# A change to a kernel

A Trainium2 kernel in Tile. Each change is traced through the code before it is run; then its result is given, and at the end why.

## The inputs

From the reference program:

~~~python
D_MODEL = 1024
BATCH = 1
SEQ = 256
DEPTH = 2
HEAD_DIM = 64
ROPE_THETA = 10000.0
NORM_EPS = 1e-6
Q_BLOCK = 128
NEG_INF = -1e30
FORCE_SELECT = 1e9
NSA_HEADS = 8
NSA_KV_GROUPS = 2
NSA_HEADS_PER_GROUP = NSA_HEADS // NSA_KV_GROUPS
NSA_CMP_LEN = 32
NSA_CMP_STRIDE = 16
NSA_SEL_LEN = 64
NSA_SEL_TOPK = 16
NSA_WINDOW = 512
NSA_BRANCHES = 3
MOBA_HEADS = 8
MOBA_BLOCK = 256
MOBA_TOPK = 3
MEM_LEN = 256
MEM_HEADS = 4
RET_HEADS = 4
RET_QK_DIM = D_MODEL // RET_HEADS
RET_V_DIM = 2 * D_MODEL // RET_HEADS
RET_CHUNK = 128
NSA_Q_W = NSA_HEADS * HEAD_DIM
NSA_KV_W = NSA_KV_GROUPS * HEAD_DIM
MOBA_W = MOBA_HEADS * HEAD_DIM
MEM_W = MEM_HEADS * HEAD_DIM
RET_QK_W = RET_HEADS * RET_QK_DIM
RET_V_W = RET_HEADS * RET_V_DIM
EVEN_SPLITS = (NSA_Q_W, NSA_KV_W, NSA_KV_W, NSA_KV_W, NSA_KV_W, NSA_KV_W, NSA_KV_W,
               NSA_BRANCHES * NSA_HEADS, NSA_Q_W,
               MOBA_W, MOBA_W, MOBA_W, MOBA_W,
               MEM_W, MEM_W)
def setup_inputs(seed: int = 0) -> dict:
    key = jax.random.key(seed)
    ks = jax.random.split(key, 24)
    def nrm(k, shape, scale):
        return jax.random.normal(k, shape, jnp.float32) * scale
    def gain(k):
        return 1.0 + nrm(k, (D_MODEL,), 0.02)
    x = nrm(ks[0], (BATCH, SEQ, D_MODEL), 1.0)
    mem = nrm(ks[1], (BATCH, MEM_LEN, D_MODEL), 1.0)
    positions = jnp.broadcast_to(jnp.arange(SEQ, dtype=jnp.int32)[None, :], (BATCH, SEQ))
    cmp_in = NSA_CMP_LEN * HEAD_DIM
    return {
        'x': x,
        'mem': mem,
        'positions': positions,
        'l0_norm_g': gain(ks[2]),
        'l0_w_in': nrm(ks[3], (D_MODEL, EVEN_IN_W), D_MODEL ** -0.5),
        'l0_nsa_gate_b': nrm(ks[4], (NSA_BRANCHES * NSA_HEADS,), 0.1),
        'l0_cmp_pe_k': nrm(ks[5], (NSA_CMP_LEN, HEAD_DIM), 0.1),
        'l0_cmp_w1_k': nrm(ks[6], (NSA_CMP_LEN, HEAD_DIM, HEAD_DIM), cmp_in ** -0.5),
        'l0_cmp_w2_k': nrm(ks[7], (HEAD_DIM, HEAD_DIM), HEAD_DIM ** -0.5),
        'l0_cmp_pe_v': nrm(ks[8], (NSA_CMP_LEN, HEAD_DIM), 0.1),
        'l0_cmp_w1_v': nrm(ks[9], (NSA_CMP_LEN, HEAD_DIM, HEAD_DIM), cmp_in ** -0.5),
        'l0_cmp_w2_v': nrm(ks[10], (HEAD_DIM, HEAD_DIM), HEAD_DIM ** -0.5),
        'l0_w_mem_kv': nrm(ks[11], (D_MODEL, 2 * MEM_W), D_MODEL ** -0.5),
        'l0_w_out': nrm(ks[12], (EVEN_OUT_W, D_MODEL), EVEN_OUT_W ** -0.5),
        'l1_norm_g': gain(ks[13]),
        'l1_w_in': nrm(ks[14], (D_MODEL, ODD_IN_W), D_MODEL ** -0.5),
        'l1_w_mem_kv': nrm(ks[15], (D_MODEL, 2 * MEM_W), D_MODEL ** -0.5),
        'l1_w_out': nrm(ks[16], (ODD_OUT_W, D_MODEL), ODD_OUT_W ** -0.5),
        'mem_norm_g': gain(ks[17]),
        'final_norm_g': gain(ks[18]),
    }
def setup_inputs(seed=0):
    import zlib
    import numpy as np
    out = dict(_drawn_inputs(seed))
    spreads = {}
    factors = {'l0_norm_g': 8.0,
     'l0_nsa_gate_b': 8.0,
     'l0_cmp_pe_k': 8.0,
     'l0_cmp_pe_v': 4.818,
     'l1_norm_g': 2.733,
     'l1_w_mem_kv': 3.138,
     'mem_norm_g': 8.0,
     'final_norm_g': 2.912}
    for name, (base, spread) in spreads.items():
        noise = np.random.default_rng([zlib.crc32(name.encode()), seed]).standard_normal(out[name].shape)
        drawn = base * np.exp(spread * noise) if base else spread * noise
        out[name] = jnp.asarray(drawn.astype(out[name].dtype))
    for name, factor in factors.items():
        out[name] = (out[name] * factor).astype(out[name].dtype)
    return out
~~~

## The kernel

This version passes the check below.

~~~python
from contextlib import ExitStack
import numpy as np
import concourse.bass as bass
import concourse.tile as tile
from concourse import mybir
from concourse._compat import with_exitstack
F32 = mybir.dt.float32
F32R = mybir.dt.float32r
I32 = mybir.dt.int32
AF = mybir.ActivationFunctionType
ALU = mybir.AluOpType
AX = mybir.AxisListType
P = 128
T = 256
D = 1024
KT = 8
EPS = 1e-6
NV = 8
NS = 8
NRAW = 6
CUT = 256
BANKS = {"pj": 3, "tr": 1, "s": 2, "t": 1, "o": 1}
NEG = -1e30
MAGIC = 12582912.0
PI_LO = 3.1415925
C1 = 6.28125
C2 = 0.0019350051879882812
C3 = 2 * np.pi - C1 - C2
C_ID = 0
C_CAUSAL = 128
C_CMP = 512
C_TMASK = 542
C_FREQ = 544
C_RFREQ = 576
C_END = 577
V_G0 = 0
V_GM = 8
V_GATE = 16
V_PEK = 40
V_PEV = 72
V_END = 104
@with_exitstack
def trunk(
    ctx: ExitStack,
    tc: tile.TileContext,
    xT: bass.AP,
    memT: bass.AP,
    xtok: bass.AP,
    memtok: bass.AP,
    pos: bass.AP,
    posrow: bass.AP,
    vec: bass.AP,
    cst: bass.AP,
    decay: bass.AP,
    w1: bass.AP,
    w2: bass.AP,
    grow: bass.AP,
    w512: bass.AP,
    w280: bass.AP,
    wout: bass.AP,
    out: bass.AP,
):
    nc = tc.nc
    sb = ctx.enter_context(tc.tile_pool(name="sb", bufs=1))
    pp = ctx.enter_context(tc.tile_pool(name="pp", bufs=4, space=bass.MemoryType.PSUM))
    V, S, G, PE = nc.vector, nc.scalar, nc.gpsimd, nc.tensor
    count = [0]
    def tl(tag, shape, bufs=1, dt=F32):
        count[0] += 1
        return sb.tile(shape, dt, tag=tag, bufs=bufs, name=f"{tag}_{count[0]}")
    def bank(tag):
        count[0] += 1
        return pp.tile([P, 512], F32, tag=tag, bufs=BANKS[tag], name=f"{tag}_{count[0]}")
    def load(t, src):
        nc.sync.dma_start(t, src)
        return t
    def after(ins, *others):
        for other in others:
            tc.add_manual_dep(ins.ins, other.ins.name,
                              mybir.DependencyInfo(mybir.DependencyClass.Sync, mybir.DependencyReason.DATA), reason="pair")
    def side_by_side(todo, *others):
        for i, (out, lhs, rhs, start, stop, *shared) in enumerate(todo):
            ins = PE.matmul(out, lhs, rhs, start=start, stop=stop, skip_group_check=bool(shared))
            if i == 0:
                after(ins, *others)
            else:
                tc.keep_in_program_order(ins)
    def rsqrt(y, v, n):
        i1 = tl("rs_i", [P, 16], 2, I32)[:, :n]
        t = tl("rs_t", [P, 16], 2)[:, :n]
        V.tensor_scalar(i1, v.bitcast(I32), 1, None, op0=ALU.logical_shift_right)
        V.tensor_scalar(y.bitcast(I32), i1, -1.0, 1597463007.0, op0=ALU.mult, op1=ALU.add)
        for _ in range(3):
            V.tensor_tensor(t, y, y, ALU.mult)
            V.scalar_tensor_tensor(t, t, -0.5, v, op0=ALU.mult, op1=ALU.mult)
            V.scalar_tensor_tensor(y, t, 1.5, y, op0=ALU.add, op1=ALU.mult)
    def split(raw, cols, tag=None):
        hi = tl(tag or "whi", [P, 1024], NV if tag else 4, F32R)[:, :cols]
        lo = tl(tag or "wlo", [P, 1024], NV if tag else 4, F32R)[:, :cols]
        S.copy(hi, raw)
        V.tensor_tensor(lo, raw, hi.bitcast(F32), ALU.subtract)
        return hi, lo
    def units(src, idx, cols):
        for u in range(4):
            raw = ahead.pop(0) if ahead else load(tl("raw", [P, 1024], NRAW)[:, : 2 * cols], src[idx + u // 2][:, (u % 2) * 2 * cols : (u % 2 + 1) * 2 * cols])
            wh, wl = split(raw, 2 * cols)
            yield 2 * u, wh, wl
    def mm3(ps, lh, ll, rh, rl, start, stop, shared=False):
        PE.matmul(ps, lh, rh, start=start, stop=False, skip_group_check=shared)
        PE.matmul(ps, lh, rl, start=False, stop=False, skip_group_check=shared)
        PE.matmul(ps, ll, rh, start=False, stop=stop, skip_group_check=shared)
    def project(src, idx, lhs, cols=512, tag="pj"):
        hi, lo = lhs
        ps = [bank(tag) for _ in range(2)]
        for k0, wh, wl in units(src, idx, cols):
            for tok in range(2):
                for j in range(2):
                    kt = k0 + j
                    ts = slice(tok * P, (tok + 1) * P)
                    cs = slice(j * cols, (j + 1) * cols)
                    mm3(ps[tok][:, :cols], hi[:, kt, ts], lo[:, kt, ts], wh[:, cs], wl[:, cs], kt == 0, kt == KT - 1)
        return [p[:, :cols] for p in ps]
    def turned_unit(ps, lhs, wh, wl, kts, cts):
        hi, lo = lhs
        for ct in cts:
            for j, kt in enumerate(kts):
                c = slice(j * 512 + ct * P, j * 512 + ct * P + P)
                mm3(ps[ct // 2][:, (ct % 2) * T : (ct % 2 + 1) * T], wh[:, c], wl[:, c], hi[:, kt], lo[:, kt],
                    kt == 0 and ct % 2 == 0, kt == KT - 1, True)
    def project_turned(src, idx, lhs):
        ps = [bank("pj") for _ in range(2)]
        for kt, wh, wl in units(src, idx, 512):
            turned_unit(ps, lhs, wh, wl, (kt, kt + 1), range(4))
        return ps
    def project_rows(src, idx, lhs, cols=512):
        hi, lo = lhs
        ps = [bank("pj") for _ in range(2)]
        ws = list(units(src, idx, cols))
        for tok in range(2):
            ts = slice(tok * P, (tok + 1) * P)
            for k0, wh, wl in ws:
                for j in range(2):
                    cs = slice(j * cols, (j + 1) * cols)
                    mm3(ps[tok], hi[:, k0 + j, ts], lo[:, k0 + j, ts], wh[:, cs], wl[:, cs], k0 + j == 0, k0 + j == KT - 1)
        return ps
    def project_wide(src, idx, both):
        for half in range(2):
            ps = [bank("pj") for _ in range(2)]
            for u in range(2):
                raw = load(tl("raw", [P, 1024], NRAW),
                           src[idx + u].rearrange("p (k c) -> p k c", k=4)[:, :, half * 256 : half * 256 + 256])
                wh, wl = split(raw, 1024)
                for ct in range(2):
                    for j in range(4):
                        kt = 4 * u + j
                        c = slice(j * 256 + ct * P, j * 256 + ct * P + P)
                        PE.matmul(ps[ct], wh[:, c], both[:, :, kt], start=kt == 0, stop=False, skip_group_check=True)
                        PE.matmul(ps[ct][:, T:], wl[:, c], both[:, 0, kt], start=False, stop=kt == KT - 1,
                                  skip_group_check=True)
            e = tl("rot_a", [P, 512], 2).rearrange("p (k t) -> p k t", k=2)
            for ct in range(2):
                S.copy(e[:, ct], ps[ct][:, T:])
                V.tensor_tensor(e[:, ct], ps[ct][:, :T], e[:, ct], ALU.add)
            yield e
    def project_mem(src, idx, lhs):
        hi, lo = lhs
        ps = [bank("pj") for _ in range(2)]
        for k0, wh, wl in units(src, idx, 512):
            turned_unit(ps, lhs, wh, wl, (k0, k0 + 1), range(2))
            for tok in range(2):
                for j in range(2):
                    kt = k0 + j
                    ts = slice(tok * P, (tok + 1) * P)
                    c = slice(j * 512 + 256, j * 512 + 512)
                    mm3(ps[1][:, tok * T : (tok + 1) * T], hi[:, kt, ts], lo[:, kt, ts], wh[:, c], wl[:, c],
                        kt == 0 and tok == 0, kt == KT - 1, True)
        return ps
    def halves(src, idx, half):
        for u in range(2):
            raw = load(tl("raw", [P, 1024], NRAW),
                       src[idx + u].rearrange("p (k c) -> p k c", k=4)[:, :, half * 256 : half * 256 + 256])
            wh, wl = split(raw, 1024)
            for j in range(4):
                yield 4 * u + j, wh[:, j * 256 : (j + 1) * 256], wl[:, j * 256 : (j + 1) * 256]
    def project_half(src, idx, lhs, half):
        hi, lo = lhs
        ps = bank("pj")
        for kt, wh, wl in halves(src, idx, half):
            for i in range(2):
                c = slice(i * P, (i + 1) * P)
                out = ps[:, i * T : (i + 1) * T]
                if half == 0:
                    mm3(out, wh[:, c], wl[:, c], hi[:, kt], lo[:, kt], kt == 0 and i == 0, kt == KT - 1, True)
                else:
                    mm3(out, hi[:, kt, c], lo[:, kt, c], wh, wl, kt == 0 and i == 0, kt == KT - 1, True)
        return ps
    def spread(col, dst):
        b = bank("tr")
        for tok in range(2):
            PE.matmul(b[:, tok * P : (tok + 1) * P], col[:, tok : tok + 1].to_broadcast([P, P]), ident,
                      start=True, stop=True)
        V.tensor_copy(dst, b[:, :T])
    def transposes(blocks, tag="t"):
        b = bank(tag)
        for i, a in enumerate(blocks):
            PE.transpose(b[:, i * P : (i + 1) * P], a, ident)
        return b[:, : P * len(blocks)]
    def rotate(ps, cos, sin, heads, half):
        n = heads * 2 * half
        shp = [P, heads, 2, half]
        pv = ps.rearrange("p (h two d) -> p h two d", h=heads, two=2)
        a = tl("rot_a", [P, 512], 2)[:, :n]
        b = tl("rot_b", [P, 512])[:, :n]
        cb = cos.unsqueeze(1).unsqueeze(1).to_broadcast(shp)
        sbr = sin.unsqueeze(1).to_broadcast(shp)
        V.tensor_tensor(a.rearrange("p (h two d) -> p h two d", h=heads, two=2), pv, cb, ALU.mult)
        V.tensor_tensor(b.rearrange("p (h two d) -> p h two d", h=heads, two=2), pv[:, :, ::-1, :], sbr, ALU.mult)
        V.tensor_tensor(a, a, b, ALU.add)
        return a
    def gain_split(raw, g, hi, lo, k0, kts):
        for kt in kts:
            r = raw[:, kt - k0]
            if g is gain0 and kt == 0:
                V.tensor_scalar(hi[:, kt], r, g[:, kt : kt + 1], None, op0=ALU.mult)
            else:
                S.activation(hi[:, kt], r, AF.Copy, scale=g[:, kt : kt + 1])
            V.scalar_tensor_tensor(lo[:, kt], r, g[:, kt : kt + 1], hi[:, kt].bitcast(F32),
                                   op0=ALU.mult, op1=ALU.subtract)
    gain0 = tl("gain0", [P, KT])
    warm = tl("p", [P, 2, 512], 3)[:, 0]
    V.memset(warm, 0.0)
    vect = tl("vec", [P, V_END])
    cpak = tl("cst", [P, C_END])
    ident = cpak[:, C_ID : C_ID + P]
    xrow = [tl("v4", [P, D], NV) for _ in range(2)]
    posi = tl("pos", [P, 2], 1, I32)
    posr = tl("yf", [P, T], 2, I32)
    xb = tl("big", [P, 2, KT, T], 2, F32R)
    xh, xl = xb[:, 0], xb[:, 1]
    yn = tl("y", [P, 2, 4, T], 2, F32R)
    ym = tl("ym", [P, 2, 2, T], 1, F32R)
    seed = tl("pt", [P, 2, 512], 2)[:, 0, :1]
    V.memset(seed, 0.0)
    ps_n = [bank("pj") for _ in range(2)]
    xraw, wraw = [], []
    for q in range(4):
        if q % 2 == 0:
            xraw.append(tl("raw", [P, 1024], NRAW).rearrange("p (k t) -> p k t", k=4))
        wraw.append(tl("raw", [P, 1024], NRAW))
    with tc.manual_schedule(engines={mybir.EngineType.SP, mybir.EngineType.Activation}):
        nc.scalar.dma_start(gain0, vec[:, V_G0 : V_G0 + KT])
        load(xraw[0][:, 0:1], xT[:, 0:1])
        nc.scalar.dma_start(wraw[0][:, 0:256], w512[0][:, 0:256])
        load(wraw[0][:, 256:512], w512[0][:, 256:512])
        load(xraw[0][:, 1:2], xT[:, 1:2])
        load(wraw[0][:, 512:1024], w512[0][:, 512:1024])
        S.activation(seed, seed, AF.Sin)
        for q in range(1, 4):
            load(xraw[q // 2][:, 2 * (q % 2) : 2 * (q % 2) + 2], xT[:, 2 * q : 2 * q + 2])
            load(wraw[q], w512[q // 2][:, (q % 2) * 1024 : (q % 2 + 1) * 1024])
        load(vect, vec)
        load(cpak, cst)
        load(posi, pos)
        load(posr, posrow.to_broadcast([P, T]))
        ahead = [load(tl("raw", [P, 1024], NRAW), w512[2][:, u * 1024 : (u + 1) * 1024]) for u in range(2)]
        for tok in range(2):
            load(xrow[tok], xtok[:, tok])
    wb = bank("t")
    for _ in range(3):
        PE.matmul(wb[:, :256], warm[:, 0:P], warm[:, :256], start=True, stop=True)
    def first_columns(w, kt, c0, n):
        wh, wl = split(w, n)
        for a, x in ((wh, xh), (wh, xl), (wl, xh)):
            for ct in range(c0 // P, (c0 + n) // P):
                PE.matmul(ps_n[ct // 2][:, (ct % 2) * T : (ct % 2 + 1) * T], a[:, ct * P - c0 : ct * P - c0 + P], x[:, kt],
                          start=kt == 0 and ct % 2 == 0 and a is wh and x is xh, stop=False, skip_group_check=True)
    for kt in range(KT):
        w = wraw[kt // 2][:, (kt % 2) * 512 : (kt % 2 + 1) * 512]
        gain_split(xraw[kt // 4], gain0, xh, xl, 4 * (kt // 4), (kt,))
        if kt == 0:
            for c0 in (0, 256):
                first_columns(w[:, c0 : c0 + 256], 0, c0, 256)
        elif kt == 1:
            first_columns(w, 1, 0, 512)
        else:
            turned_unit(ps_n, (xh, xl), *split(w, 512), (kt,), range(4))
    rstd0 = tl("rstd0", [P, 2])
    rq0 = tl("rq0", [P, 2])
    rb0 = tl("rb", [P, T], 2)
    def row_scale(rows, rstd, width):
        ss = tl("ss", [P, 2], 2)
        for tok in range(2):
            S.activation(rows[tok], rows[tok], AF.Square, accum_out=ss[:, tok : tok + 1])
        V.tensor_scalar(ss, ss, 1.0 / width, EPS, op0=ALU.mult, op1=ALU.add)
        rsqrt(rstd, ss, 2)
    names = ["nz", "ksw", "nq", "e0", "m0", "mz", "mq", "mk", "mv", "e1", "m1",
             "rq0", "rk0", "rv0", "rz0", "rv1", "rz1", "rq1", "rk1", "rv2", "rz2", "rv3", "rz3"]
    W = {n: 2 * i for i, n in enumerate(names)}
    row_scale(xrow, rstd0, D)
    V.tensor_scalar(rq0, rstd0, 0.125, None, op0=ALU.mult)
    spread(rstd0, rb0)
    ang = tl("tmp2", [P, 512], 3)[:, :320]
    kk = tl("tmp2", [P, 512], 3)[:, :320]
    sn = tl("trig", [P, 320], 2)
    cs = tl("trig", [P, 320], 2)
    posf = tl("posf", [P, 2])
    V.tensor_copy(posf, posi)
    V.tensor_copy(kk[:, :T], posr)
    V.tensor_scalar(ang[:, 64:], kk[:, :T], cpak[:, C_RFREQ : C_RFREQ + 1], None, op0=ALU.mult)
    for tok in range(2):
        V.tensor_scalar(ang[:, 32 * tok : 32 * tok + 32], cpak[:, C_FREQ : C_FREQ + 32], posf[:, tok : tok + 1], None,
                        op0=ALU.mult)
    V.tensor_scalar(kk, ang, float(1 / (2 * np.pi)), MAGIC, op0=ALU.mult, op1=ALU.add)
    V.tensor_scalar(kk, kk, -MAGIC, None, op0=ALU.add)
    for c in (C1, C2, C3):
        V.scalar_tensor_tensor(ang, kk, -float(c), ang, op0=ALU.mult, op1=ALU.add)
    V.tensor_scalar(ang, ang, PI_LO, -PI_LO, op0=ALU.min, op1=ALU.max)
    S.activation(sn, ang, AF.Sin)
    S.activation(cs, ang, AF.Sin, scale=0.5)
    S.activation(cs, cs, AF.Square)
    S.activation(cs, cs, AF.Copy, scale=-2.0, bias=1.0)
    tabs = {}
    for name, rs in (("q", rq0), ("k", rstd0)):
        ct = tl("ct" + name, [P, 2, 32])
        st = tl("st" + name, [P, 2, 2, 32])
        for tok in range(2):
            r = rs[:, tok : tok + 1]
            V.tensor_scalar(ct[:, tok], cs[:, 32 * tok : 32 * tok + 32], r, None, op0=ALU.mult)
            V.tensor_scalar(st[:, tok, 0], sn[:, 32 * tok : 32 * tok + 32], r, -1.0, op0=ALU.mult, op1=ALU.mult)
            V.tensor_scalar(st[:, tok, 1], sn[:, 32 * tok : 32 * tok + 32], r, None, op0=ALU.mult)
        tabs[name] = (ct, st)
    def pair_of(ps):
        return ps.rearrange("p (k t) -> p k t", k=2) if len(ps.shape) == 2 else ps
    def gate_path(ps, rb, szT):
        z = tl("tmp2", [P, 512], 3).rearrange("p (k t) -> p k t", k=2)
        V.scalar_tensor_tensor(z, pair_of(ps), 0.5,
                               rb.unsqueeze(1).to_broadcast([P, 2, T]), op0=ALU.mult, op1=ALU.mult)
        S.activation(szT, z, AF.Tanh)
        V.scalar_tensor_tensor(szT, szT, 1.0, z, op0=ALU.add, op1=ALU.mult)
    def scaled(ps, rb, scale, dst):
        V.scalar_tensor_tensor(dst, pair_of(ps), scale,
                               rb.unsqueeze(1).to_broadcast([P, 2, T]), op0=ALU.mult, op1=ALU.mult)
    def pair_half(hh):
        return slice(64 * hh, 64 * hh + 64)
    szn = tl("v4", [P, 4, T], NV)
    for i in range(2):
        gate_path(ps_n[i], rb0, szn[:, 2 * i : 2 * i + 2])
    def rot_transpose(ps, name, done):
        for tok in range(2):
            r = rotate(ps[tok], tabs[name][0][:, tok], tabs[name][1][:, tok], 8, 32)
            b = transposes([r[:, i * P : (i + 1) * P] for i in range(4)], "tr")
            done(b.rearrange("p (k t) -> p k t", t=P), slice(tok * P, (tok + 1) * P))
    def heads(ps, name):
        dst = tl("v4", [P, 4, T], NV)
        rot_transpose(ps, name, lambda b, ts: S.copy(dst[:, :, ts], b))
        return dst
    SPAN = (slice(0, P), slice(P, 3 * P))
    WHOLE = (slice(0, T), slice(T, 2 * T))
    read = []
    def pair_scores(q, k, spans):
        s = [bank("s") for _ in range(2)]
        side_by_side([(s[hh][:, a], q[pair_half(hh), tok * P : tok * P + P], k[pair_half(hh), : a.stop - a.start], True, True)
                      for tok, a in enumerate(spans) for hh in range(2)], *read)
        read.clear()
        return [[s[hh][:, a] for a in spans] for hh in range(2)], s
    def causal_weights(ss, gate):
        p = tl("p", [P, 2, 512], 3)
        mx = tl("mx", [P, 2, 2], 3)
        sm = tl("sm", [P, 2, 2], 3)
        for hh in range(2):
            for tok, a in enumerate(SPAN):
                seen = V.tensor_tensor_reduce(p[:, hh, a], ss[hh][tok], cpak[:, C_CAUSAL + a.start : C_CAUSAL + a.stop],
                                              -1.0, 3e38, ALU.add, ALU.min, mx[:, hh, tok : tok + 1])
                S.activation(p[:, hh, a], p[:, hh, a], AF.Exp, bias=mx[:, hh, tok : tok + 1], scale=-1.0,
                             accum_out=sm[:, hh, tok : tok + 1])
        read.append(seen)
        pt = tl("pt", [P, 2, 512], 2)
        for hh in range(2):
            V.reciprocal(sm[:, hh], sm[:, hh])
            if gate is not None:
                V.tensor_tensor(sm[:, hh], sm[:, hh], gate[:, :, hh], ALU.mult)
            for tok, a in enumerate(SPAN):
                if 2 * hh + tok == (0 if gate is None else 3):
                    S.activation(p[:, hh, a], p[:, hh, a], AF.Copy, scale=sm[:, hh, tok : tok + 1])
                else:
                    V.tensor_scalar(p[:, hh, a], p[:, hh, a], sm[:, hh, tok : tok + 1], None, op0=ALU.mult)
            got = S.copy(pt[:, hh, :384], transposes([p[:, hh, i * P : (i + 1) * P] for i in range(3)]))
        return pt, got
    def causal_values(pt, v, o, first, last, shared=False):
        return [(o[hh * 64 : hh * 64 + 64, kt * P : T], v(hh, kt), pt[:, hh, kt * T : kt * P + T],
                 first and kt == 0, last and kt == 1, *[1] * shared) for kt in range(2) for hh in range(2)]
    def gated(o, szT, y, kt):
        yf = tl("yf", [P, T], 2)
        V.tensor_tensor(yf, o[:, :T], szT, ALU.mult)
        S.copy(y[:, 0, kt], yf)
        V.tensor_tensor(y[:, 1, kt], yf, y[:, 0, kt].bitcast(F32), ALU.subtract)
    def mem_keys(ps, rstd, rb, kT, v):
        scaled(ps[0], rb, 1.0, kT)
        for tok in range(2):
            S.activation(v[:, tok], ps[1][:, tok * T : (tok + 1) * T], AF.Copy, scale=rstd[:, tok : tok + 1])
    def mem_attention(eqT, kT, v, szT, y, together):
        for pr in range(2):
            if pr == 0 or not together:
                o = bank("o")
                todo, done = [], []
            p = tl("p", [P, 2, 512], 3)
            pt = tl("pt", [P, 2, 512], 2)
            mx = tl("mx", [P, 2, 2], 3)
            sm = tl("sm", [P, 2, 2], 3)
            _, ss = pair_scores(eqT[:, pr], kT[:, pr], WHOLE)
            for hh in range(2):
                s = ss[hh]
                V.tensor_reduce(mx[:, hh], s.rearrange("p (a k) -> p a k", a=2), AX.X, ALU.max, negate=True)
                for tok in range(2):
                    a = slice(tok * T, (tok + 1) * T)
                    seen = S.activation(p[:, hh, a], s[:, a], AF.Exp, bias=mx[:, hh, tok : tok + 1],
                                        accum_out=sm[:, hh, tok : tok + 1])
            read.append(seen)
            for hh in range(2):
                V.reciprocal(sm[:, hh], sm[:, hh])
                for tok in range(2):
                    a = slice(tok * T, (tok + 1) * T)
                    if 2 * hh + tok == 3:
                        S.activation(p[:, hh, a], p[:, hh, a], AF.Copy, scale=sm[:, hh, tok : tok + 1])
                    else:
                        V.tensor_scalar(p[:, hh, a], p[:, hh, a], sm[:, hh, tok : tok + 1], None, op0=ALU.mult)
                got = S.copy(pt[:, hh], transposes([p[:, hh, tok * T + kt * P : tok * T + (kt + 1) * P]
                                                    for kt in range(2) for tok in range(2)]))
            c = slice(pr * T, (pr + 1) * T) if together else slice(0, T)
            todo += [(o[hh * 64 : hh * 64 + 64, c], v[:, kt, (2 * pr + hh) * 64 : (2 * pr + hh + 1) * 64],
                      pt[:, hh, kt * T : (kt + 1) * T], kt == 0 and c.start == 0, kt == 1, *[1] * together) for kt in range(2) for hh in range(2)]
            done.append(got)
            if pr == 0 and together:
                continue
            side_by_side(todo, *done)
            for i in range(0 if together else pr, pr + 1):
                gated(o[:, i * T : (i + 1) * T] if together else o, szT[:, i], y, i)
    kS = vsw = nq = gates = kcBD = vcR = pcT = eqS = szm = mh = ml = rstdm = rbm = memk = memv = szb = mq = mk = mvt = yb = k1m = v1m = None
    def sparse_keys():
        nonlocal kS, vsw
        ps = project(w512, W["ksw"], (xh, xl), tag="s")
        kS = tl("s2", [P, 2, T], NS)
        vsw = tl("s2", [P, 2, T], NS)
        b = bank("tr")
        for tok in range(2):
            r = rotate(ps[tok][:, :256], tabs["k"][0][:, tok], tabs["k"][1][:, tok], 4, 32)
            for i in range(2):
                PE.transpose(b[:, i * T + tok * P : i * T + (tok + 1) * P], r[:, i * P : (i + 1) * P], ident)
            S.activation(vsw[:, tok], ps[tok][:, 256:], AF.Copy, scale=rstd0[:, tok : tok + 1])
        S.copy(kS, b.rearrange("p (k t) -> p k t", k=2))
    def sparse_queries():
        nonlocal nq
        nq = heads(project(w512, W["nq"], (xh, xl)), "q")
    def compress():
        nonlocal gates, kcBD, vcR
        ps = project(w280, 0, (xh, xl), 280)
        w1t = [load(tl("v4", [P, 16, 64], NV), w1[i]) for i in range(2)]
        w2t = tl("yf", [P, T], 2)[:, :P]
        for i in range(2):
            load(w2t[64 * i : 64 * i + 64], w2)
        gates = tl("gates", [P, 2, 24])
        b = bank("o")
        for tok in range(2):
            r = rotate(ps[tok][:, :128], tabs["k"][0][:, tok], tabs["k"][1][:, tok], 2, 32)
            vct = tl("yf", [P, T], 2)[:, :P]
            S.activation(vct, ps[tok][:, 128:256], AF.Copy, scale=rstd0[:, tok : tok + 1])
            PE.transpose(b[:, tok * P : (tok + 1) * P], r, ident)
            PE.transpose(b[:, T + tok * P : T + (tok + 1) * P], vct, ident)
            V.scalar_tensor_tensor(gates[:, tok], ps[tok][:, 256:280], rstd0[:, tok : tok + 1],
                                   vect[:, V_GATE : V_GATE + 24], op0=ALU.mult, op1=ALU.add)
        S.activation(gates, gates, AF.Exp, scale=-1.0)
        V.tensor_scalar(gates, gates, 1.0, None, op0=ALU.add)
        V.reciprocal(gates, gates)
        kcBD = tl("kcbd", [P, 30])
        G.memset(kcBD, 0.0)
        srep = tl("yf", [P, T], 2)[64:].rearrange("p (g a n) -> p g a n", g=2, a=4)
        G.memset(srep, 0.0)
        vcR = tl("vcr", [P, 2, 2, 64])
        G.memset(vcR, 0.0)
        blks = []
        for i in range(2):
            blk = tl("tmp2", [P, 512], 3)[:, :480].rearrange("p (a g n) -> p a g n", a=16, g=2)
            pe = vect[:, (V_PEK, V_PEV)[i] : (V_PEK, V_PEV)[i] + 32].rearrange("p (b l) -> p b l", b=2)
            for l2 in range(2):
                for g in range(2):
                    gs = slice(g * 64, (g + 1) * 64)
                    win = b[gs, i * T + l2 : i * T + T]
                    src = bass.AP(tensor=win.tensor, offset=win.offset, ap=[list(win.ap[0]), [2, 16], [16, 15]])
                    got = V.tensor_tensor(blk[l2 * 64 : (l2 + 1) * 64, :, g, :], src,
                                          pe[gs, l2].unsqueeze(2).to_broadcast([64, 16, 15]), ALU.add)
            blks.append(blk)
        hb = bank("s")
        side_by_side([(hb[64 * i : 64 * i + 64, :30], w1t[i][:, lp], blks[i][:, lp].rearrange("p g n -> p (g n)"),
                       lp == 0, lp == 15) for lp in range(16) for i in range(2)], got)
        h = tl("hid", [P, 30])
        S.activation(h, hb[:, :30], AF.Exp, scale=-1.0)
        V.tensor_scalar(h, h, 1.0, None, op0=ALU.add)
        V.reciprocal(h, h)
        V.tensor_tensor(h, hb[:, :30], h, ALU.mult)
        for g in range(2):
            V.tensor_copy(srep[:, g, :, :15], h[64:, g * 15 : (g + 1) * 15].unsqueeze(1).to_broadcast([64, 4, 15]))
        PE.matmul(hb[:64, 64:94], w2t[:64, 0:64], h[:64], start=True, stop=True)
        for g in range(2):
            PE.matmul(hb[:, 128 + g * 64 : 192 + g * 64], srep[:, g].rearrange("p a b -> p (a b)"),
                      w2t[64:, 64:128], start=True, stop=True)
        for g in range(2):
            S.copy(kcBD[g * 64 : (g + 1) * 64, g * 15 : (g + 1) * 15], hb[:64, 64 + g * 15 : 79 + g * 15])
        for a in range(4):
            rows = slice(32 * a, 32 * a + 15)
            S.copy(vcR[rows, a // 2, a % 2], hb[rows, 128 + 64 * (a % 2) : 192 + 64 * (a % 2)])
    def compressed_scores():
        nonlocal nq, gates, kcBD, pcT
        s = bank("s")
        for tok in range(2):
            for pr in range(4):
                c = (tok * 4 + pr) * 30
                PE.matmul(s[:, c : c + 30], nq[:, pr, tok * P : (tok + 1) * P], kcBD, start=True, stop=True)
        sc = tl("sc", [P, 2, 8, 15])
        V.tensor_tensor(sc, s[:, :240].rearrange("p (a h n) -> p a h n", a=2, h=8),
                        cpak[:, C_CMP : C_CMP + 30].rearrange("p (a n) -> p a n", a=2).unsqueeze(2)
                        .to_broadcast([P, 2, 8, 15]), ALU.add)
        mx = tl("cmx", [P, 2, 8])
        V.tensor_reduce(mx, sc, AX.X, ALU.max)
        V.tensor_tensor(sc, sc, mx.unsqueeze(3).to_broadcast([P, 2, 8, 15]), ALU.subtract)
        pc = tl("tmp2", [P, 512], 3).rearrange("p (a h n) -> p a h n", a=2, h=8)
        G.memset(pc, 0.0)
        S.activation(sc, sc, AF.Exp)
        V.tensor_reduce(mx, sc, AX.X, ALU.add)
        V.reciprocal(mx, mx)
        V.tensor_tensor(mx, mx, gates[:, :, 0:8], ALU.mult)
        V.tensor_tensor(mx, mx, cpak[:, C_TMASK : C_TMASK + 2].unsqueeze(2).to_broadcast([P, 2, 8]), ALU.mult)
        V.tensor_tensor(pc[:, :, :, :15], sc, mx.unsqueeze(3).to_broadcast([P, 2, 8, 15]), ALU.mult)
        pcT = tl("s2", [P, 2, T], NS)
        b = transposes([pc[:, tok, 4 * u : 4 * u + 4].rearrange("p h n -> p (h n)") for u in range(2) for tok in range(2)])
        S.copy(pcT.rearrange("p u t -> p (u t)"), b)
    def sparse_pair(pr):
        nonlocal kS, vsw, nq, gates, vcR, pcT
        o = bank("o")
        PE.matmul(o[:, :T], vcR[:, pr % 2].rearrange("p g f -> p (g f)"), pcT[:, pr // 2], start=True, stop=False)
        todo, done = [], []
        for br in (1, 2):
            pt, got = causal_weights(pair_scores(nq[:, pr], kS[:, br - 1], SPAN)[0],
                                     gates[:, :, br * 8 + 2 * pr : br * 8 + 2 * pr + 2])
            todo += causal_values(pt, lambda g, kt, br=br: vsw[:, kt, (br - 1) * P + g * 64 : (br - 1) * P + g * 64 + 64],
                                  o, False, br == 2)
            done.append(got)
        side_by_side(todo, *done)
        gated(o, szn[:, pr], yn, pr)
    def memory_queries():
        nonlocal eqS, szm
        eqS = tl("s2", [P, 2, T], NS)
        szm = tl("s2", [P, 2, T], NS)
        ps_e = project_turned(w512, W["e0"], (xh, xl))
        scaled(ps_e[0], rb0, 0.125, eqS)
        gate_path(ps_e[1], rb0, szm)
    def memory_rows():
        nonlocal mh, ml
        mb = tl("big", [P, 2, KT, T], 2, F32R)
        mh, ml = mb[:, 0], mb[:, 1]
        for q in range(2):
            mraw = load(tl("raw", [P, 1024], NRAW), memT[:, 4 * q : 4 * q + 4].rearrange("p k t -> p (k t)"))
            gain_split(mraw.rearrange("p (k t) -> p k t", k=4), vect[:, V_GM : V_GM + 8], mh, ml, 4 * q,
                       range(4 * q, 4 * q + 4))
    def memory_scale():
        nonlocal rstdm, rbm
        mrow = [load(tl("raw", [P, 1024], NRAW), memtok[:, tok]) for tok in range(2)]
        rstdm = tl("rstdm", [P, 2])
        row_scale(mrow, rstdm, D)
        rbm = tl("rbm", [P, T])
        spread(rstdm, rbm)
    def memory_keys():
        nonlocal mh, ml, rstdm, rbm, memk, memv
        memk = tl("s2", [P, 2, T], NS)
        memv = tl("s2", [P, 2, T], NS)
        mem_keys(project_mem(w512, W["m0"], (mh, ml)), rstdm, rbm, memk, memv)
    def memory_group():
        nonlocal eqS, szm, memk, memv
        mem_attention(eqS, memk, memv, szm, ym, False)
    def block_gates():
        nonlocal szb
        szb = tl("v4", [P, 4, T], NV)
        ps = project_turned(w512, W["mz"], (xh, xl))
        for i in range(2):
            gate_path(ps[i], rb0, szb[:, 2 * i : 2 * i + 2])
    def block_queries():
        nonlocal mq
        mq = heads(project(w512, W["mq"], (xh, xl)), "q")
    def block_keys():
        nonlocal mk
        mk = heads(project(w512, W["mk"], (xh, xl)), "k")
    def block_values():
        nonlocal mvt
        mvt = tl("v4", [P, 2, 512], NV)
        ps = project(w512, W["mv"], (xh, xl))
        for tok in range(2):
            S.activation(mvt[:, tok], ps[tok], AF.Copy, scale=rstd0[:, tok : tok + 1])
    def block_pairs(*prs):
        nonlocal szb, mq, mk, mvt, yb
        if prs[0] == 0:
            yb = tl("y", [P, 2, 4, T], 2, F32R)
        o = bank("o")
        todo, done = [], []
        for i, pr in enumerate(prs):
            pt, got = causal_weights(pair_scores(mq[:, pr], mk[:, pr], SPAN)[0], None)
            todo += causal_values(pt, lambda hh, kt, pr=pr: mvt[:, kt, (2 * pr + hh) * 64 : (2 * pr + hh) * 64 + 64],
                                  o[:, i * T : (i + 1) * T], i == 0, True, len(prs) > 1)
            done.append(got)
        side_by_side(todo, *done)
        for i, pr in enumerate(prs):
            gated(o[:, i * T : (i + 1) * T], szb[:, pr], yb, pr)
    def memory_keys1():
        nonlocal k1m
        k1m = tl("s2", [P, 2, T], NS)
        scaled(project_half(w512, W["m1"], (mh, ml), 0), rbm, 1.0, k1m)
    def memory_values1():
        nonlocal v1m
        v1m = tl("s2", [P, 2, T], NS)
        ps = project_half(w512, W["m1"], (mh, ml), 1)
        for tok in range(2):
            S.activation(v1m[:, tok], ps[:, tok * T : (tok + 1) * T], AF.Copy, scale=rstdm[:, tok : tok + 1])
    sparse_keys()
    sparse_queries()
    compress()
    memory_queries()
    compressed_scores()
    block_gates()
    block_keys()
    memory_rows()
    for pr in range(4):
        sparse_pair(pr)
    memory_scale()
    memory_keys()
    memory_group()
    block_queries()
    block_values()
    block_pairs(0)
    block_pairs(1)
    block_pairs(2)
    block_pairs(3)
    memory_keys1()
    def part(acc, tok, c0, n, y, k, wh, wl, start, stop):
        ts = slice(tok * P, (tok + 1) * P)
        mm3(acc[tok][c0 // 512][:, c0 % 512 : c0 % 512 + n], y[:, 0, k, ts], y[:, 1, k, ts], wh[:, c0 : c0 + n],
            wl[:, c0 : c0 + n], start, stop, tok == 1 and c0 >= 512)
    def out_project(todo, last=False):
        acc = [[bank("pj"), bank("pj")], [bank("pj"), bank("tr")]]
        total = len(todo)
        kept = []
        for i, (piece, y, k0) in enumerate(todo):
            for u in range(2):
                raw = load(tl("raw", [P, 1024], NRAW), wout[piece][:, u * 1024 : (u + 1) * 1024])
                late = last and i >= total - 2
                wh, wl = split(raw, 1024, "v4" if last and i == total - 1 else None)
                if late:
                    kept.append((y, k0 + u, wh, wl))
                    continue
                for tok in range(2):
                    for c in range(2):
                        part(acc, tok, c * 512, 512, y, k0 + u, wh, wl, i == 0 and u == 0,
                             not last and i == total - 1 and u == 1)
        if last:
            rest = bank("s")
            for tok, c0, n in ((0, 0, 512), (0, 512, 512), (1, 0, 512), (1, 512, 512 - CUT), (1, 1024 - CUT, CUT)):
                for j, k in enumerate(kept):
                    dst = [[rest, rest]] * 2 if c0 + CUT == D else acc
                    part(dst, tok, c0, n, *k, c0 + CUT == D and j == 0, j == len(kept) - 1)
            acc.append(rest)
        return acc
    x0 = [load(tl("v4", [P, D], NV), xtok[:, tok]) for tok in range(2)]
    g1 = load(tl("v4", [P, D], NV), grow[0:1].to_broadcast([P, D]))
    acc = out_project([(1, yn, 0), (2, yn, 2), (0, ym, 0), (3, yb, 0), (4, yb, 2)])
    x1 = tl("big", [P, 2, KT, T], 2, F32R)
    x1h, x1l = x1[:, 0], x1[:, 1]
    ss1 = tl("ss1", [P, 2, 2])
    rstd1 = tl("rstd1", [P, 2])
    rb1 = tl("rb", [P, T], 2)
    for tok in range(2):
        ts = slice(tok * P, (tok + 1) * P)
        for c in range(2):
            cc = slice(c * 512, (c + 1) * 512)
            V.tensor_tensor(x0[tok][:, cc], acc[tok][c], x0[tok][:, cc], ALU.add)
            xg = tl("tmp2", [P, 512], 3)
            V.tensor_tensor(xg, x0[tok][:, cc], g1[:, cc], ALU.mult)
            b = transposes([xg[:, i * P : (i + 1) * P] for i in range(4)], "tsso"[2 * tok + c]).rearrange("p (k t) -> p k t", t=P)
            ks = slice(4 * c, 4 * c + 4)
            S.copy(x1h[:, ks, ts], b)
            V.tensor_tensor(x1l[:, ks, ts], b, x1h[:, ks, ts].bitcast(F32), ALU.subtract)
            junk = tl("rot_b", [P, 512])
            S.activation(junk, x0[tok][:, cc], AF.Square, accum_out=ss1[:, tok, c : c + 1])
    v1 = tl("v1", [P, 2])
    V.tensor_tensor(v1, ss1[:, :, 0], ss1[:, :, 1], ALU.add)
    V.tensor_scalar(v1, v1, 1.0 / D, EPS, op0=ALU.mult, op1=ALU.add)
    rsqrt(rstd1, v1, 2)
    spread(rstd1, rb1)
    ctr = tl("ctr", [P, T])
    str_ = tl("str", [P, 2, T])
    V.tensor_tensor(ctr, cs[:, 64:], rb1, ALU.mult)
    V.scalar_tensor_tensor(str_[:, 0], sn[:, 64:], -1.0, rb1, op0=ALU.mult, op1=ALU.mult)
    V.tensor_tensor(str_[:, 1], sn[:, 64:], rb1, ALU.mult)
    def ret_v(h, how):
        ps = how(w512, W[f"rv{h}"], (x1h, x1l))
        vh = tl("v4", [P, 2, 512], NV, F32R)
        vl = tl("v4", [P, 2, 512], NV, F32R)
        for tok in range(2):
            r = rstd1[:, tok : tok + 1]
            S.activation(vh[:, tok], ps[tok], AF.Copy, scale=r)
            V.scalar_tensor_tensor(vl[:, tok], ps[tok], r, vh[:, tok].bitcast(F32), op0=ALU.mult, op1=ALU.subtract)
        return vh, vl
    memory_values1()
    vs = [ret_v(0, project_rows)]
    wide_e = project_wide(w512, W["e1"], x1)
    eqS1 = tl("s2", [P, 2, T], NS)
    szm1 = tl("s2", [P, 2, T], NS)
    scaled(next(wide_e), rb1, 0.125, eqS1)
    gate_path(next(wide_e), rb1, szm1)
    ym1 = tl("ym", [P, 2, 2, T], 1, F32R)
    mem_attention(eqS1, k1m, v1m, szm1, ym1, True)
    def ret_qk(name):
        both = tl("v4", [P, 2, 2, T], NV)
        for i, pv in enumerate(project_wide(w512, W[name], x1)):
            b = tl("rot_b", [P, 512]).rearrange("p (k t) -> p k t", k=2)
            V.tensor_tensor(both[:, i], pv, ctr.unsqueeze(1).to_broadcast([P, 2, T]), ALU.mult)
            V.tensor_tensor(b, pv[:, ::-1, :], str_, ALU.mult)
            V.tensor_tensor(both[:, i], both[:, i], b, ALU.add)
        return [both[:, i] for i in range(2)]
    def ret_head(h, q, k, vh, vl, sz, y):
        dec = load(tl("tmp2", [P, 512], 3)[:, :384], decay[h])
        s = bank("s")
        for d in range(2):
            PE.matmul(s[:, 0:T], k[:, d, 0:P], q[:, d], start=d == 0, stop=d == 1)
        for d in range(2):
            PE.matmul(s[:, T : T + P], k[:, d, P:T], q[:, d, P:T], start=d == 0, stop=d == 1)
        sd = tl("p", [P, 2, 512], 3)[:, 0, :384]
        V.tensor_tensor(sd, s[:, :384], dec, ALU.mult)
        shl = tl("pt", [P, 2, 512], 2, F32R)
        sh, sl = shl[:, 0, :384], shl[:, 1, :384]
        S.copy(sh, sd)
        V.tensor_tensor(sl, sd, sh.bitcast(F32), ALU.subtract)
        for tok in range(2):
            o = bank("os"[tok])
            for j in range(tok + 1):
                cc = slice((0, P, T)[tok + j], (0, P, T)[tok + j] + P)
                mm3(o, sh[:, cc], sl[:, cc], vh[:, j], vl[:, j], j == 0, j == tok)
            st6 = tl("bn6", [P, 6], 2)
            mv = tl("bn2", [P, 2], 2)
            rs = tl("bnr", [P, 2], 2)
            V.bn_stats(st6, o)
            V.bn_aggr(mv, st6)
            V.tensor_scalar(mv[:, 1:2], mv[:, 1:2], EPS, None, op0=ALU.add)
            rsqrt(rs[:, 0:1], mv[:, 1:2], 1)
            V.scalar_tensor_tensor(rs[:, 1:2], mv[:, 0:1], -1.0, rs[:, 0:1], op0=ALU.mult, op1=ALU.mult)
            on = tl("tmp2", [P, 512], 3)
            S.activation(on, o, AF.Identity, scale=rs[:, 0:1], bias=rs[:, 1:2])
            V.tensor_tensor(on, on, sz[:, tok], ALU.mult)
            b = transposes([on[:, i * P : (i + 1) * P] for i in range(4)]).rearrange("p (k t) -> p k t", t=P)
            ts = slice(tok * P, (tok + 1) * P)
            S.copy(y[:, 0, :, ts], b)
            V.tensor_tensor(y[:, 1, :, ts], b, y[:, 0, :, ts].bitcast(F32), ALU.subtract)
    ys = [(5, ym1, 0)]
    for h in range(4):
        if h % 2 == 0:
            qs = ret_qk(f"rq{h // 2}")
            kks = ret_qk(f"rk{h // 2}")
        vh, vl = vs.pop(0) if vs else ret_v(h, project)
        ps = project(w512, W[f"rz{h}"], (x1h, x1l))
        sz = tl("v4", [P, 2, 512], NV)
        for tok in range(2):
            S.activation(sz[:, tok], ps[tok], AF.Silu, scale=rstd1[:, tok : tok + 1])
        if h == 0:
            y01 = tl("big", [P, 2, 2, 4, T], 2, F32R)
        y = y01[:, h] if h < 2 else tl("y", [P, 2, 4, T], 2, F32R)
        ret_head(h, qs[h % 2], kks[h % 2], vh, vl, sz, y)
        ys += [(6 + 2 * h, y, 0), (7 + 2 * h, y, 2)]
    gf = load(tl("v4", [P, D], NV), grow[1:2].to_broadcast([P, D]))
    acc = out_project(ys, True)
    root = tl("root", [P, 2])
    V.memset(root, EPS)
    tc.keep_in_program_order(S.activation(root[:, 1:2], root[:, 0:1], AF.Sqrt))
    for tok in range(2):
        ts = slice(tok * P, (tok + 1) * P)
        cuts = ((0, 512), (512, 512)) if tok == 0 else ((0, 512), (512, 512 - CUT), (1024 - CUT, CUT))
        ss2 = tl("ss2", [P, 8], 2)
        r = ss2[:, 7:8]
        xg = tl("p", [P, 2, 512], 3).rearrange("p a b -> p (a b)")
        for i, (c0, n) in enumerate(cuts):
            cc = slice(c0, c0 + n)
            late = i == len(cuts) - 1
            if c0 + CUT == D:
                V.tensor_tensor(x0[tok][:, cc], acc[2][:, 512 - CUT : 512], x0[tok][:, cc], ALU.add)
            else:
                bc = slice(c0, (c0 // 512 + 1) * 512)
                V.tensor_tensor(x0[tok][:, bc], acc[tok][c0 // 512], x0[tok][:, bc], ALU.add)
            junk = tl("rot_a", [P, 512], 2)[:, :n]
            S.activation(junk, x0[tok][:, cc], AF.Square, accum_out=ss2[:, i : i + 1])
            if i == 0:
                V.tensor_scalar(ss2[:, 4:5], ss2[:, 0:1], 1.0 / D, EPS, op0=ALU.mult, op1=ALU.add)
            elif not late:
                V.scalar_tensor_tensor(ss2[:, 4:5], ss2[:, i : i + 1], 1.0 / D, ss2[:, 4:5], op0=ALU.mult, op1=ALU.add)
            if not late:
                V.tensor_tensor(xg[:, cc], x0[tok][:, cc], gf[:, cc], ALU.mult)
        S.activation(r, ss2[:, len(cuts) - 1 : len(cuts)], AF.Sqrt, scale=1.0 / D, bias=ss2[:, 4:5])
        V.reciprocal(r, r)
        if tok == 0:
            G.tensor_scalar(xg[:, 0:512], xg[:, 0:512], r, None, op0=ALU.mult)
        else:
            S.activation(xg[:, 0:512], xg[:, 0:512], AF.Copy, scale=r)
        for i, (c0, n) in enumerate(cuts[1:]):
            cc = slice(c0, c0 + n)
            if i == len(cuts) - 2:
                V.scalar_tensor_tensor(xg[:, cc], x0[tok][:, cc], r, gf[:, cc], op0=ALU.mult, op1=ALU.mult)
            else:
                V.tensor_scalar(xg[:, cc], xg[:, cc], r, None, op0=ALU.mult)
        (nc.sync if tok == 0 else nc.scalar).dma_start(out[ts, 0:512], xg[:, 0:512])
        nc.sync.dma_start(out[ts, 512:1024], xg[:, 512:1024])
def _constants():
    f4 = np.float32
    c = np.zeros((P, C_END), f4)
    c[:, C_ID : C_ID + P] = np.eye(P, dtype=f4)
    i = np.arange(P)
    diag = np.where(i[None, :] <= i[:, None], 0.0, NEG).astype(f4)
    c[:, C_CAUSAL : C_CAUSAL + P] = diag
    c[:, C_CAUSAL + T : C_CAUSAL + T + P] = diag
    n = np.arange(15)
    for tok in range(2):
        t = tok * P + i
        c[:, C_CMP + 15 * tok : C_CMP + 15 * tok + 15] = np.where(16 * n[None, :] + 31 <= t[:, None], 0.0, NEG)
        c[:, C_TMASK + tok] = (t >= 31).astype(f4)
    inv = lambda e: f4(1) / ((10000.0 ** e.astype(np.float64)).astype(f4))
    lin = np.arange(128, dtype=f4) * (f4(1) / f4(127))
    lin[-1] = 1.0
    c[:, C_FREQ : C_FREQ + 32] = inv(np.arange(0, 64, 2, dtype=f4) / f4(64))
    c[:, C_RFREQ] = inv(lin)
    dec = np.zeros((4, P, 384), f4)
    for h in range(4):
        g = 1.0 - 2.0 ** (-5.0 - h)
        d0 = np.arange(T)[None, :] - i[:, None]
        dec[h, :, :T] = np.where(d0 >= 0, g ** np.maximum(d0, 0), 0.0) / 16.0
        dec[h, :, T:] = dec[h, :, :P]
    return c, dec
def _arrays(a):
    f4 = np.float32
    a = {k: np.asarray(v) for k, v in a.items()}
    def chunk(w, cols):
        n = len(cols) if not isinstance(cols, slice) else cols.stop - cols.start
        return w[:, cols].reshape(2, 4, P, n).transpose(0, 2, 1, 3).reshape(2, P, 4 * n)
    def turned(m):
        return m.T.reshape(KT, P, T).transpose(1, 0, 2)
    def rows(m):
        return m.reshape(2, P, D).transpose(1, 0, 2)
    w0, w1 = a["l0_w_in"], a["l1_w_in"]
    order = [4 * (n % 2) + n // 2 for n in range(8)]
    hcols = np.concatenate([np.arange(64) + 64 * h for h in order])
    sl = lambda s, n: slice(s, s + n)
    ar = lambda s, n: np.arange(s, s + n)
    ch = {
        "e0": (w0, sl(3864, 512)), "nz": (w0, 1304 + hcols), "mz": (w0, sl(3352, 512)),
        "ksw": (w0, np.concatenate([ar(768, 128), ar(1024, 128), ar(896, 128), ar(1152, 128)])),
        "nq": (w0, hcols), "m0": (a["l0_w_mem_kv"], sl(0, 512)),
        "mq": (w0, sl(1816, 512)), "mk": (w0, sl(2328, 512)), "mv": (w0, sl(2840, 512)),
        "e1": (w1, sl(6144, 512)), "m1": (a["l1_w_mem_kv"], sl(0, 512)),
    }
    for i in range(2):
        ch[f"rq{i}"] = (w1, sl(512 * i, 512))
        ch[f"rk{i}"] = (w1, sl(1024 + 512 * i, 512))
    for h in range(4):
        ch[f"rv{h}"] = (w1, sl(2048 + 512 * h, 512))
        ch[f"rz{h}"] = (w1, sl(4096 + 512 * h, 512))
    names = ["nz", "ksw", "nq", "e0", "m0", "mz", "mq", "mk", "mv", "e1", "m1",
             "rq0", "rk0", "rv0", "rz0", "rv1", "rz1", "rq1", "rk1", "rv2", "rz2", "rv3", "rz3"]
    w512 = np.concatenate([chunk(*ch[n]) for n in names])
    gcols = np.array([1280 + 8 * br + h for br in range(3) for h in order])
    w280 = chunk(w0, np.concatenate([ar(512, 256), gcols]))
    o0, o1 = a["l0_w_out"], a["l1_w_out"]
    wo = np.concatenate([o0[1024:1280], o0[hcols], o0[512:1024], o1[2048:2304], o1[:2048]])
    wout = wo.reshape(14, 2, P, D).transpose(0, 2, 1, 3).reshape(14, P, 2 * D)
    pe = lambda p: np.tile(p.reshape(16, 2, 64).transpose(2, 1, 0).reshape(64, 32), (2, 1))
    vec = np.concatenate([
        a["l0_norm_g"].reshape(KT, P).T, a["mem_norm_g"].reshape(KT, P).T,
        np.tile(a["l0_nsa_gate_b"][gcols - 1280][None], (P, 1)),
        pe(a["l0_cmp_pe_k"]), pe(a["l0_cmp_pe_v"])], axis=1)
    cw1 = np.stack([a["l0_cmp_w1_" + s].reshape(16, P, 64).transpose(1, 0, 2) for s in "kv"])
    cw2 = np.concatenate([a["l0_cmp_w2_k"], a["l0_cmp_w2_v"]], axis=1)
    c, dec = _constants()
    return {
        "xT": turned(a["x"][0]), "memT": turned(a["mem"][0]), "xtok": rows(a["x"][0]), "memtok": rows(a["mem"][0]),
        "pos": a["positions"][0].reshape(2, P).T, "posrow": a["positions"], "vec": vec, "cst": c, "decay": dec, "w1": cw1, "w2": cw2,
        "grow": np.stack([a["l1_norm_g"], a["final_norm_g"]]), "w512": w512, "w280": w280, "wout": wout,
    }
def kernel(**inputs):
    import concourse.bacc as bacc
    from concourse.bass_utils import run_bass_kernel_spmd
    nc = bacc.Bacc("TRN2", target_bir_lowering=False, num_devices=1)
    arrays, args = {}, []
    for name, v in _arrays(inputs).items():
        v = np.ascontiguousarray(v)
        arrays["in_" + name] = v
        args.append(nc.dram_tensor("in_" + name, v.shape, mybir.dt.from_np(v.dtype), kind="ExternalInput").ap())
    args.append(nc.dram_tensor("out_y", (T, D), F32, kind="ExternalOutput").ap())
    with tile.TileContext(nc, schedule_with_timeline_sim=True) as tc:
        trunk(tc, *args)
    r = run_bass_kernel_spmd(nc, [arrays], core_ids=[0])
    return r.results[0]["out_y"].reshape(1, T, D)
~~~

## The check

Each version is built for the chip and then run in the instruction-level simulator with its race detector on. The run must end, and the outputs must be finite and agree with the reference within bounds. A version can fail by a data race, a semaphore race, a deadlock, NaN or inf, wrong values, a read of memory that it has not written, or a refusal by the build. The simulator fills memory that was never written with NaN and refuses most reads of bytes that still belong to an earlier tile. Tile gives a tile its slot at its first write; tiles of one tag take their slots in the order in which the code first writes them, while other ready work may be reordered; a deadlock over slots is found when the kernel is built. The race detector takes semaphore waits and drains, with what follows from them, as order. Queue order serves between TensorE's matmuls and transposes, except in the row-tile case below; on another engine it does not order a compute instruction's write after an earlier compute instruction's read, whatever the distance. It also counts as data races, when nothing orders them, two engines on one PSUM bank and 32-partition quadrant, reads included; two matmuls from different row tiles of one tiling mode into one bank and quadrant; and two Pool instructions in which different Q7 cores both read or both write the same 16 partitions, the cores being counted from each operand's start partition. A wait on an engine's compute instruction covers its earlier compute instructions. Most reads of SBUF or PSUM bytes last written under another tensor's name are refused, padding included.

## Change 1, to the kernel above

~~~diff
--- before.py
+++ after.py
@@ -475,8 +475,9 @@
         G.memset(kcBD, 0.0)
         srep = tl("yf", [P, T], 2)[64:].rearrange("p (g a n) -> p g a n", g=2, a=4)
         G.memset(srep, 0.0)
-        vcR = tl("vcr", [P, 2, 2, 64])
-        G.memset(vcR, 0.0)
+        vcR = [tl(f"vcr{i}", [P, 2, 2, 64], 1, F32R) for i in range(2)]
+        for half in vcR:
+            G.memset(half.bitcast(F32), 0.0)
         blks = []
         for i in range(2):
             blk = tl("tmp2", [P, 512], 3)[:, :480].rearrange("p (a g n) -> p a g n", a=16, g=2)
@@ -498,7 +499,8 @@
         V.reciprocal(h, h)
         V.tensor_tensor(h, hb[:, :30], h, ALU.mult)
         for g in range(2):
-            V.tensor_copy(srep[:, g, :, :15], h[64:, g * 15 : (g + 1) * 15].unsqueeze(1).to_broadcast([64, 4, 15]))
+            V.tensor_copy(srep[:, g].rearrange("p a (b n) -> p (a b) n", b=2)[:, :, :15],
+                          h[64:, g * 15 : (g + 1) * 15].unsqueeze(1).to_broadcast([64, 8, 15]))
         PE.matmul(hb[:64, 64:94], w2t[:64, 0:64], h[:64], start=True, stop=True)
         for g in range(2):
             PE.matmul(hb[:, 128 + g * 64 : 192 + g * 64], srep[:, g].rearrange("p a b -> p (a b)"),
@@ -506,8 +508,10 @@
         for g in range(2):
             S.copy(kcBD[g * 64 : (g + 1) * 64, g * 15 : (g + 1) * 15], hb[:64, 64 + g * 15 : 79 + g * 15])
         for a in range(4):
-            rows = slice(32 * a, 32 * a + 15)
-            S.copy(vcR[rows, a // 2, a % 2], hb[rows, 128 + 64 * (a % 2) : 192 + 64 * (a % 2)])
+            rows = slice(32 * a, 32 * a + 32)
+            raw = hb[rows, 128 + 64 * (a % 2) : 192 + 64 * (a % 2)]
+            S.copy(vcR[0][rows, a // 2, a % 2], raw)
+            V.tensor_tensor(vcR[1][rows, a // 2, a % 2], raw, vcR[0][rows, a // 2, a % 2].bitcast(F32), ALU.subtract)
     def compressed_scores():
         nonlocal nq, gates, kcBD, pcT
         s = bank("s")
@@ -522,21 +526,25 @@
         mx = tl("cmx", [P, 2, 8])
         V.tensor_reduce(mx, sc, AX.X, ALU.max)
         V.tensor_tensor(sc, sc, mx.unsqueeze(3).to_broadcast([P, 2, 8, 15]), ALU.subtract)
-        pc = tl("tmp2", [P, 512], 3).rearrange("p (a h n) -> p a h n", a=2, h=8)
+        pcr = tl("pcr", [P, 2, 8, 2, 16], 1, F32R)
+        pc = pcr.bitcast(F32)
         G.memset(pc, 0.0)
         S.activation(sc, sc, AF.Exp)
         V.tensor_reduce(mx, sc, AX.X, ALU.add)
         V.reciprocal(mx, mx)
         V.tensor_tensor(mx, mx, gates[:, :, 0:8], ALU.mult)
         V.tensor_tensor(mx, mx, cpak[:, C_TMASK : C_TMASK + 2].unsqueeze(2).to_broadcast([P, 2, 8]), ALU.mult)
-        V.tensor_tensor(pc[:, :, :, :15], sc, mx.unsqueeze(3).to_broadcast([P, 2, 8, 15]), ALU.mult)
-        pcT = tl("s2", [P, 2, T], NS)
-        b = transposes([pc[:, tok, 4 * u : 4 * u + 4].rearrange("p h n -> p (h n)") for u in range(2) for tok in range(2)])
+        V.tensor_tensor(sc, sc, mx.unsqueeze(3).to_broadcast([P, 2, 8, 15]), ALU.mult)
+        S.copy(pcr[:, :, :, 0, :15], sc)
+        V.tensor_tensor(pcr[:, :, :, 1, :15], sc, pc[:, :, :, 0, :15], ALU.subtract)
+        pcT = tl("s2", [P, 2, T], NS, F32R)
+        b = transposes([pc[:, tok, 4 * u : 4 * u + 4].rearrange("p h b n -> p (h b n)") for u in range(2) for tok in range(2)])
         S.copy(pcT.rearrange("p u t -> p (u t)"), b)
     def sparse_pair(pr):
         nonlocal kS, vsw, nq, gates, vcR, pcT
         o = bank("o")
-        PE.matmul(o[:, :T], vcR[:, pr % 2].rearrange("p g f -> p (g f)"), pcT[:, pr // 2], start=True, stop=False)
+        for half in vcR:
+            PE.matmul(o[:, :T], half[:, pr % 2].rearrange("p g f -> p (g f)"), pcT[:, pr // 2], start=half is vcR[0], stop=False)
         todo, done = [], []
         for br in (1, 2):
             pt, got = causal_weights(pair_scores(nq[:, pr], kS[:, br - 1], SPAN)[0],
~~~

### Trace

1. The diff, hunk by hunk.
 - `compress`, allocation: the single tile `vcr` [P,2,2,64] F32 becomes two tiles, tags `vcr0` and `vcr1`, same shape, F32R, one buffer each. Both are zeroed by `G.memset(half.bitcast(F32), 0.0)`.
 - `compress`, `srep` fill: the copy now writes 8 blocks of 15 columns at pitch 16 instead of 4 at pitch 32, per group.
 - `compress`, evacuation: `rows` grows from 15 to 32 partitions. `S.copy` writes `vcR[0]`, and `V.tensor_tensor` writes the remainder to `vcR[1]`, both reading bank `hb` (PSUM tag `s`).
 - `compressed_scores`: `pc` leaves tag `tmp2` for a new tag `pcr` [P,2,8,2,16] F32R. `sc` is scaled in place, then split into a high and a low slot. `pcT` (tag `s2`) becomes F32R.
 - `sparse_pair`: one matmul into `o` becomes two, over `vcR[0]` and `vcR[1]`.

2. Do the new `srep` indices fit? `srep` is `tl("yf", [P, T], 2)[64:]`, 256 columns as g=2, a=4, n=32. `srep[:, g]` is [64,4,32], and the split with b=2 gives [64,8,16], cut to 15. The source `h[64:, g*15:(g+1)*15]` broadcasts to [64,8,15]. First trip: a=0 fills columns 0..14 and 16..30. Middle, a=2: 64..78 and 80..94. Last, a=3: 96..110 and 112..126. Columns 15 and 31 of each block of 32 keep the zeros of `G.memset(srep, 0.0)`. All 128 columns are defined.

3. Does reading 32 rows of `hb` reach unwritten PSUM? The matmul `PE.matmul(hb[:, 128 + g * 64 : 192 + g * 64], srep[:, g]..., w2t[64:, 64:128], start=True, stop=True)` writes all 128 partitions and 64 columns for each g. For a=0 the read is rows 0..31, columns 128..191; for a=3 it is rows 96..127, columns 192..255. Both are written, and rows 15 and 31 of each block are products with zero columns, hence zero.

4. Can ScalarE and VectorE collide on `hb`? For a given a, the subtract reads `vcR[0][rows, ...]`, which the preceding `S.copy` wrote, so it waits for that copy on the same quadrant. The next copy, a+1, is on another quadrant. The Trainium skill's PSUM page counts a collision per bank and quadrant, so overlap there is harmless; Tile also serializes pairs of engines on one bank. The subtract has one PSUM input and one SBUF input, both starting at partition 32a. Closed.

5. Are both `vcR` tiles fully defined before the matmul? The evacuation fills only `[rows, a // 2, a % 2]`; for a=0 this is [0:32, 0, 0] and for a=3 [96:128, 1, 1]. The rest comes from the two memsets through the F32 view of the same tile, so the bytes stay under the same name. Zero has the same bits in both dtypes. The Trainium skill does not say that a zero written through an F32 view may not feed an F32R matmul, so nothing printed refutes this operand.

6. Is the split arithmetic right? `sc` is [P,2,8,15]. `S.copy(pcr[:, :, :, 0, :15], sc)` writes the rounded value, and VectorE writes `sc` minus it into slot 1. Column 15 of both slots holds the memset zero. `pc[:, tok, 4*u : 4*u+4]` is [P,4,2,16], flattened to 128. After the transpose, row 32h + 16b + n holds slot b of block n. `vcR` rows 32a + n and 32a + 16 + n hold the same block value, so the contraction adds high and low. The two matmuls add the high and low parts of the values. All four products are present.

7. Does the accumulation flag hold? `start=half is vcR[0]` gives True then False, on `o[:, :T]`, 128 partitions by 256 columns. The first clears the bits and overwrites; the second finds them set and adds. The `causal_values` matmuls follow with first False and the last one stopping. Both operands are F32R, and PE order is fixed between full-array matmuls. The values stand.

8. Are the memsets ordered with later writers? The `pcr` memset on Pool precedes the ScalarE and VectorE writes to the same tile; Tile tracks that overlap. The Pool writes of `vcR[0]` and `vcR[1]` start at partition 0 in different tiles. Removing `pc` from `tmp2` only takes one allocation out of a 3-slot rotation whose remaining order is unchanged, so no new slot wait appears.

9. Does SBUF still hold everything? The pool `sb` keeps each tag for the whole kernel. Bytes per partition, before the change:
 - `whi` and `wlo` 4×4096 each: 32768. `raw` 6×4096: 24576. Running 57344.
 - `v4` 8×4096: 32768. `big` 2×16384: 32768. Running 122880.
 - `y` 2×8192: 16384. `ym` 4096. `s2` 8×2048: 16384. Running 159744.
 - `p` 3×4096: 12288. `pt` 2×4096: 8192. `tmp2` 3×2048: 6144. Running 186368.
 - `rot_a` 4096, `rot_b` 2048, `yf` 2048, `rb` 2048. Running 196608.
 - `trig` 2560, `cst` 2308, `str` 2048, `ctr` 1024, `rbm` 1024. Running 205572.
 - `vcr` 1024, `sc` 960, `ctq`/`ctk` 512, `stq`/`stk` 1024, `vec` 416. Running 209508.
 - `rs_i` and `rs_t` 256, `gates` 192, `kcbd` 120, `hid` 120, `cmx` 64, `mx` and `sm` 96, `ss2` 64, `gain0` 32. Running 210452.
 - `pos`, `rstd0`, `rq0`, `posf`, `rstdm`, `rstd1`, `v1`, `root` at 8 each: 64. `ss` 16, `ss1` 16, `bn6` 48, `bn2` 16, `bnr` 16. Total 210628.

10. What is the limit? The Trainium skill's page on SBUF gives 224 KiB active on trn2 less 16 KiB of descriptor scratch, about 208 KiB: 212992 bytes. The old kernel leaves at most 2364 bytes, and rounding small tiles to 32 bytes would take about 500 of those. This agrees with the old version building.

11. What does the change add? `vcr0` plus `vcr1` is 2048 against 1024, so +1024. `pcr` is 2·8·2·16 = 512 words, so +2048. Nothing is given back: `tmp2` keeps its three slots of 2048 because `ang`, `blks`, `z` and others still use the tag, and `pcT` has the same size. The new total is 213700, over 212992 by 708 bytes even without padding.

12. Weighing. Indices, initialisation, PSUM sharing and arithmetic all close. The one fault is space, met at build before any instruction runs and independent of schedule. The residual doubt is whether the builder's exact limit is the 208 KiB stated with "about". The forecast is a refusal by the build for lack of SBUF.

Verdict before the run: the build refuses it (chance of passing: 9 in 100).

### Result

The version was refused by the build.

~~~text
ValueError: Not enough space for pool "sb" with 209.1875 kb per partition, max_allocated=0 in MemoryType.SB. There was 207.8740234375 kb per partition left
  Pool allocated at kernel.py:64
  line 908, in kernel: trunk(tc, *args)
~~~

## Trying a fix

Step 11 found this: its 213700 bytes, padded, are the message's 209.1875 kb (214208) for pool "sb", against 207.8740234375 kb (212863). At least 1345 bytes must go. Returning `pcr`, exactly 512 words, to its old `tmp2` slot frees 2048 and keeps the split.

~~~diff
--- before.py
+++ after.py
@@ -527,5 +527,5 @@
         V.tensor_reduce(mx, sc, AX.X, ALU.max)
         V.tensor_tensor(sc, sc, mx.unsqueeze(3).to_broadcast([P, 2, 8, 15]), ALU.subtract)
-        pcr = tl("pcr", [P, 2, 8, 2, 16], 1, F32R)
+        pcr = tl("tmp2", [P, 512], 3, F32R).rearrange("p (a h b n) -> p a h b n", a=2, h=8, b=2)
         pc = pcr.bitcast(F32)
         G.memset(pc, 0.0)
~~~

Dropping tag `pcr` leaves 212160 bytes, 703 under the limit. `tmp2` already holds 2048-byte slots, and the allocation returns to the place where `pc` stood, so the rotation that built before is restored; `pt` and `v4` already mix F32 and F32R. What remains is a fault hidden behind the space refusal: zeros written through an F32 view feed the F32R matmuls of `vcR`, and one more Pool memset runs. A pass is more likely than not. Chance of passing: 70 in 100.

The patched version passed the check.

The patch cures the fault: the pool now fits and the patched version passed the check, though it was not run on a chip. The zeros written through an F32 view and the extra Pool memset, which the forecast named as risks, raised no objection. No run tested them alone. Given up is the separate buffer of `pcr`, so its first write again waits for a `tmp2` slot. The split into high and low parts stays.

## Why change 1 failed

A tag reserves its buffers times its largest tile, and the sum over all tags must fit in what a partition has left. The message gives that limit.

Before the change these lines were safe because `pc` shared a slot of `tmp2` that other tiles needed anyway. The earlier kernel takes 211136 bytes with rounding, which leaves 1727: room for the second half of `vcR`, 1024 bytes, but not for the new tag as well.

On a chip. The build refuses this version, so no program exists and nothing reaches a chip.

The trace in hindsight. Steps 9 to 11 decided it, by the right cause. The unpadded sum of 210628 becomes the earlier kernel's real need when rounding of each buffer to 32 bytes adds 508.

Step 10's limit, "212992 bytes", is 129 bytes above the one that the message gives. Together with the 508 bytes of rounding, that is why step 11's excess of 708 falls short of the real 1345. The result settles step 12's doubt about the builder's exact limit.

The patched version keeps the `srep` layout, both `vcR` halves and the two matmuls, and no fault showed there.

To carry over. When a change gives a tile a tag of its own in a nearly full pool, add its bytes times its buffers in full and subtract nothing for the old tag while it still holds another tile as large; sum each buffer rounded up to 32 bytes.
